# Two-layer gated trunk with differential attention and multi-head latent attention

A Trainium2 kernel in Tile, and a series of changes to it. Each change is traced through the code, then its result is given.

Each of the two layers normalises and transposes the input into `hT` pages, projects it, runs differential attention and latent attention, gates both results and adds the output projection back onto `xs`. Weights stream through a ring: `emit_dma` loads a unit into `raw`, `emit_split` makes the rounded part `hi` on ScalarE and the remainder `lo` on VectorE, and `mm3` sums three matmuls of those parts in a PSUM bank. `group` cuts a projection into pieces, and `mix` runs other items between pieces at points set by costs and a span. Python emits the code in this order, and Tile adds the semaphores that make each read follow the writes emitted before it. Pools with fixed numbers of slots, such as 2 for `raw`, 4 for `whi` and `T`, and 16 for `B`, bound what is live.

## The inputs

The reference program's inputs, by name, type and shape:

~~~text
x: float32 [1, 512, 2048]
norm_g: float32 [2, 2048]
w_in: float32 [2, 2048, 5952]
diff_lambda: float32 [2, 4, 64]
diff_subln_g: float32 [2, 128]
mla_q_norm_g: float32 [2, 512]
mla_w_q_b: float32 [2, 512, 1536]
mla_kv_norm_g: float32 [2, 256]
mla_w_kv_b: float32 [2, 256, 2048]
w_out: float32 [2, 2048, 2048]
rel_bias: float32 [32, 16]
final_norm_g: float32 [2048]
~~~

## The kernel

This version passes the check below. Parts that the changes do not touch are left out, as marked.

~~~python
import math
from contextlib import ExitStack
import numpy as np
import concourse.bass as bass
import concourse.tile as tile
from concourse import mybir
from concourse._compat import with_exitstack
from concourse.masks import make_identity
F32 = mybir.dt.float32
F32R = mybir.dt.float32r
AF = mybir.ActivationFunctionType
ALU = mybir.AluOpType
AX = mybir.AxisListType
P = 128
S = 512
NSB = S // P
D = 2048
KD = D // P
DEPTH = 2
CHUNK = 64
DH = 64
HEADS = 8
NOPE = 128
ROPE = 64
QL = 512
KVL = 256
QH = NOPE + ROPE
BUCKETS = 32
MAX_DIST = 128
MAPS = 16
EPS = 1e-6
NEG = -1e30
LOW = -3.0e38
NVEC = 640
O_DQ, O_DK, O_DV, O_CQ, O_CKV, O_GATE = 0, 1024, 2048, 3072, 3584, 3904
RAW, BUFS = 2, 4
DLAG = (0, 1, 2, 3, 5)
MLAG = (0, 2, 3, 4)
PACE = 1.365
SQ_DVE = (0, 2)
EDGE = ((11, 13, 19, 21), (17, 23, 25, 28))
MIX_NORM = (-0.11, 0.63)
MIX_DIFF = (0.08, 1.0)
MIX_LAST = (0.05, 0.95)
MIX_LAT = (0.09, 0.97)
MIX_QR = (0.4, 1.0)
MIX_MLA = ((0.0, 1.0), (0.03, 1.0), (0.03, 1.0), (0.0, 1.0))
@with_exitstack
def tile_hybrid_trunk(ctx, tc, x, norm_g, w_in, diff_lambda, diff_subln_g, mla_q_norm_g,
                      mla_w_q_b, mla_kv_norm_g, mla_w_kv_b, w_out, rel_bias, final_norm_g,
                      onehot, cos2, sin1, out):
    nc = tc.nc
    x = x[0]
    out = out[0]
    sp = nc.sync
    def pool(name, bufs, space=None):
        kw = {} if space is None else {"space": space}
        return ctx.enter_context(tc.tile_pool(name=name, bufs=bufs, **kw))
    const = pool("const", 1)
    big = pool("big", 16)
    rawp = pool("raw", RAW)
    whip = pool("whi", BUFS)
    wlop = pool("wlo", BUFS)
    vp = pool("v", 2)
    smp = pool("sm", 4)
    ptp = pool("pt", 2)
    bip = pool("bias", 2)
    tp = pool("tmp", 4)
    op = pool("o", 2)
# ... lines 70 to 76 left out
    def B(shape, dtype, name):
        return big.tile(shape, dtype, tag="B", name=name)
    def T(name, pl=None, tag="T"):
        return (pl or tp).tile([P, 512], F32, tag=tag, name=name)
    def stat(name):
        return stp.tile([P, 8], F32, tag="st", name=name)
    def bank(name):
        return at.tile([P, 512], F32, tag="at", name=name)
    def acopy(out, in_, scale=1.0):
        nc.scalar.activation(out, in_, AF.Copy, scale=scale)
    units = []
    def add_unit(srcs, nk, w):
        units.append((srcs, nk, w))
        return len(units) - 1
    def in_units(l, cols, nk):
        w = sum(c for _, c in cols)
        ids = []
        for k0 in range(0, KD, nk):
            n = min(nk, KD - k0)
            srcs, off = [], 0
            for c0, cw in cols:
                srcs.append((off, cw, w_in[l, k0 * P:(k0 + n) * P, c0:c0 + cw].rearrange("(k p) c -> p k c", p=P)))
                off += cw
            ids.append((add_unit(srcs, n, w), k0, n))
        return ids
    def out_units(l, c, kbase):
        ids = []
        for k0 in range(0, 8, 2):
            r0 = (kbase + k0) * P
            src = w_out[l, r0:r0 + 2 * P, c * 512:(c + 1) * 512].rearrange("(k p) c -> p k c", p=P)
            ids.append((add_unit([(0, 512, src)], 2, 512), k0, 2))
        return ids
    def qr_units(l):
        ids = []
        for k0 in range(0, 4, 2):
            srcs = []
            for h in range(HEADS):
                c0 = h * QH + NOPE
                srcs.append((h * ROPE, ROPE, mla_w_q_b[l, k0 * P:(k0 + 2) * P, c0:c0 + ROPE].rearrange("(k p) c -> p k c", p=P)))
            ids.append((add_unit(srcs, 2, 512), k0, 2))
        return ids
    def qn_units(l, j):
        srcs = []
        for t in range(2):
            c0 = (2 * j + t) * QH
            srcs.append((t * NOPE, NOPE, mla_w_q_b[l, :, c0:c0 + NOPE].rearrange("(k p) c -> p k c", p=P)))
        return [(add_unit(srcs, 4, 256), 0, 4)]
    def kv_units(l, j):
        src = mla_w_kv_b[l, :, j * 512:(j + 1) * 512].rearrange("(k p) c -> p k c", p=P)
        return [(add_unit([(0, 512, src)], 2, 512), 0, 2)]
    plan = []
    for l in range(DEPTH):
        g = {}
        g["CQ"] = in_units(l, [(O_CQ, QL)], 2)
        for i in range(4):
            if i:
# ... lines 133 to 135 left out
        g["G", 3] = in_units(l, [(O_GATE + 3 * 256, 256)], 4)
        for c in range(2):
            g["GM", c] = in_units(l, [(O_GATE + 1024 + c * 512, 512)], 2)
        g["CKV"] = in_units(l, [(O_CKV, KVL + ROPE)], 3)
        g["OD", 0] = out_units(l, 0, 0)
        g["QR"] = qr_units(l)
        for j in range(4):
            g["QN", j] = qn_units(l, j)
            g["KV", j] = kv_units(l, j)
            if j:
                g["OD", j] = out_units(l, j, 0)
        for c in range(4):
            g["OM", c] = out_units(l, c, 8)
        plan.append(g)
    ring = {"dma": 0, "split": 0, "done": 0, "cur": 0}
    raws, splits, aside = {}, {}, []
    def emit_dma():
        u = ring["dma"]
        srcs, nk, w = units[u]
        raw = rawp.tile([P, 1024], F32, tag="raw", name="raw")
        view = raw[:, :nk * w].rearrange("p (k w) -> p k w", w=w)
        for off, cw, src in srcs:
            sp.dma_start(out=view[:, :, off:off + cw], in_=src)
        raws[u] = raw
        ring["dma"] += 1
        for _ in range(min(2, len(aside))):
            aside.pop(0)()
    def emit_split():
        u = ring["split"]
        _, nk, w = units[u]
        n = nk * w
        raw = raws.pop(u)
        hi = whip.tile([P, 1024], F32R, tag="whi", name="whi")
        lo = wlop.tile([P, 1024], F32R, tag="wlo", name="wlo")
        nc.scalar.activation(hi[:, :n], raw[:, :n], AF.Copy)
        nc.vector.tensor_tensor(lo[:, :n], raw[:, :n], hi[:, :n].bitcast(F32), op=ALU.subtract)
        splits[u] = (hi[:, :n].rearrange("p (k w) -> p k w", w=w), lo[:, :n].rearrange("p (k w) -> p k w", w=w))
        ring["split"] += 1
    def pump(ahead=2):
        while (ring["split"] < len(units) and ring["split"] - ring["done"] < BUFS
               and ring["split"] <= ring["cur"] + ahead and ring["split"] < ring["dma"]):
            emit_split()
            if ring["dma"] < len(units):
                emit_dma()
    def touch(u, ahead=2):
        ring["cur"] = max(ring["cur"], u)
        pump(ahead)
        return splits[u]
    def finish(u):
        splits.pop(u)
        ring["done"] += 1
    def group(ids, nb, mm, evac, order=None, ahead=2, cost=4):
        banks = {}
        left = {u: nb for u, _, _ in ids}
        seen = dict.fromkeys(range(nb), 0)
        kt = ids[-1][1] + ids[-1][2]
        if order is None:
            order = [(i, b) for i in range(len(ids)) for b in range(nb)]
        def piece(i, b):
            u, k0, n = ids[i]
            hi, lo = touch(u, ahead)
            if b not in banks:
                banks[b] = pj.tile([P, 512], F32, tag="pj", name="pj")
            for k in range(n):
                mm(banks[b], b, hi, lo, k, k0 + k, seen[b] == 0, seen[b] == kt - 1)
                seen[b] += 1
            left[u] -= 1
            if left[u] == 0:
                finish(u)
            if seen[b] == kt:
                evac(b, banks.pop(b))
        return [(ids[i][2] * cost, lambda i=i, b=b: piece(i, b)) for i, b in order]
    def mm3(dst, w, xx, stat_w, first, last):
        (whi, wlo), (xhi, xlo) = w, xx
        if stat_w:
            trio = ((whi, xhi), (whi, xlo), (wlo, xhi))
        else:
            trio = ((xhi, whi), (xlo, whi), (xhi, wlo))
        for t, (a, b) in enumerate(trio):
            nc.tensor.matmul(dst, lhsT=a, rhs=b, start=first and t == 0, stop=last and t == 2)
    def mm_T(act):
        def mm(bk, b, hi, lo, k, kb, first, last):
            c = slice(b * P, (b + 1) * P)
            mm3(bk, (hi[:, k, c], lo[:, k, c]), act(kb), True, first, last)
        return mm
    def mm_S(act, w):
        def mm(bk, b, hi, lo, k, kb, first, last):
            c = slice(b * P, (b + 1) * P)
            ahi, alo = act(kb)
            mm3(bk[:, :w], (hi[:, k, :w], lo[:, k, :w]), (ahi[:, c], alo[:, c]), False, first, last)
        return mm
    later, credit = [], [0.0]
    def run_later(c):
        credit[0] = min(credit[0] + c, 16.0) if later else 0.0
        while later and credit[0] >= later[0][0] * PACE:
            w, it = later.pop(0)
            credit[0] -= w * PACE
            it()
    def flush_later():
        while later:
            later.pop(0)[1]()
    def mix(pieces, items, span=(0.0, 1.0)):
        total = sum(c for c, _ in pieces)
        share = total * (span[1] - span[0]) / max(1e-9, sum(c for c, _ in items))
        items, t, due = list(items), 0.0, total * span[0]
        for c, pc in pieces:
            pc()
            run_later(c)
            t += c
            while items and due + items[0][0] * share * 0.5 <= t:
                w, it = items.pop(0)
                due += w * share
                it()
        for _, it in items:
            it()
    def even(fns):
        return [(1, f) for f in fns]
    def mix_at(pieces, timed):
        timed = list(timed)
        for i, (c, pc) in enumerate(pieces):
            pc()
            run_later(c)
            while timed and timed[0][0] <= i + 1:
                timed.pop(0)[1]()
        return [(n - len(pieces), it) for n, it in timed]
    def pe_t(dst, src):
        nc.tensor.transpose(dst, src, ident)
    def rsqrt(dst, src, n, inv):
        nc.vector.tensor_scalar(out=src, in0=src, scalar1=inv, scalar2=EPS, op0=ALU.mult, op1=ALU.add)
        nc.gpsimd.tensor_tensor(dst, src, mhalf[:, :n], op=ALU.pow)
    with tc.manual_schedule():
        ident = const.tile([P, P], F32, name="ident")
        make_identity(nc, ident)
        mhalf = const.tile([P, 8], F32, name="mhalf")
        nc.gpsimd.memset(mhalf, -0.5)
        xs = {}
        def load_x(src, sb, c):
            if c not in xs:
                xs[c] = B([P, NSB, 512], F32, "xs")
            sp.dma_start(out=xs[c][:, sb, :], in_=src[sb * P:(sb + 1) * P, c * 512:(c + 1) * 512])
        for q in range(4):
            load_x(x, 0, q)
        gsrc = T("gsrc")[:46, :P]
        sp.dma_start(out=gsrc[0:32], in_=norm_g.rearrange("l (k p) -> (l k) p", p=P))
# ... lines 280 to 286 left out
        cosT = const.tile([P, NSB, ROPE], F32, name="cosT")
        sinT = const.tile([P, NSB, ROPE // 2], F32, name="sinT")
        dlam = B([P, DEPTH, 2, 2, DH], F32, "dlam")
        relo = big.tile([BUCKETS, NVEC + MAPS], F32, tag="B", name="oneh")
        oneh, relb = relo[:, :NVEC], relo[:, NVEC:]
        def load_small():
            sp.dma_start(out=relb, in_=rel_bias)
            sp.dma_start(out=oneh, in_=onehot)
            sp.dma_start(out=cosT, in_=cos2.rearrange("(b p) c -> p b c", p=P))
            sp.dma_start(out=sinT, in_=sin1.rearrange("(b p) c -> p b c", p=P))
            sp.dma_start(
                out=dlam.rearrange("p l a b d -> p (l a b d)"),
                in_=diff_lambda.rearrange("l a d -> (l a d)").unsqueeze(0).to_broadcast([P, DEPTH * 4 * DH]),
            )
        gcol = const.tile([P, 46], F32, name="gcol")
        gsub = const.tile([P, DEPTH], F32, name="gsub")
        def setup_gains():
            bk = bank("gbk")
            nc.tensor.transpose(bk[:, :46], gsrc, ident[:46, :46])
            nc.vector.tensor_copy(gcol, bk[:, :46])
            for l in range(DEPTH):
                lam_init = 0.8 - 0.6 * math.exp(-0.3 * l)
                nc.vector.tensor_scalar(out=gsub[:, l:l + 1], in0=gcol[:, 44 + l:45 + l], scalar1=1.0 - lam_init, scalar2=None, op0=ALU.mult)
        def g_norm(l, kb):
            return gcol[:, l * KD + kb:l * KD + kb + 1]
        def g_q(l, kb):
            return gcol[:, 32 + l * 4 + kb:33 + l * 4 + kb]
        def g_kv(l, kb):
            return gcol[:, 40 + l * 2 + kb:41 + l * 2 + kb]
        neglam = const.tile([P, DEPTH], F32, name="neglam")
        def setup_lambda():
            prod = T("lamprod")
            pv = prod[:, :DEPTH * 2 * DH].rearrange("p (l a d) -> p l a d", l=DEPTH, a=2)
            nc.vector.tensor_tensor(pv, dlam[:, :, :, 0, :], dlam[:, :, :, 1, :], op=ALU.mult)
            ls = stat("lams")
            nc.vector.tensor_reduce(out=ls[:, 0:4].rearrange("p (l a) -> p l a", l=DEPTH), in_=pv, op=ALU.add, axis=AX.X)
            nc.scalar.activation(ls[:, 0:4], ls[:, 0:4], AF.Exp)
            for l in range(DEPTH):
                lam_init = 0.8 - 0.6 * math.exp(-0.3 * l)
                nc.vector.scalar_tensor_tensor(
                    out=neglam[:, l:l + 1], in0=ls[:, 2 * l + 1:2 * l + 2], scalar=lam_init,
                    in1=ls[:, 2 * l:2 * l + 1], op0=ALU.subtract, op1=ALU.subtract)
        btab = dr.tile([MAPS, P, NVEC + 1], F32, name="btab")
        vecd = dr.tile([MAPS, NVEC], F32, name="vecd")
        def setup_bias():
            vec = big.tile([MAPS, NVEC], F32, tag="B", name="vec")
            for c0, cw in ((0, 512), (512, NVEC - 512)):
                bk = bank("bvec")
                nc.tensor.matmul(bk[:MAPS, :cw], lhsT=relb, rhs=oneh[:, c0:c0 + cw], start=True, stop=True)
                nc.vector.tensor_copy(vec[:, c0:c0 + cw], bk[:MAPS, :cw])
            sp.dma_start(out=vecd, in_=vec)
            for m in range(MAPS):
                aside.append(lambda m=m: sp.dma_start(out=btab[m, :, 0:NVEC],
                                                      in_=vecd[m].unsqueeze(0).to_broadcast([P, NVEC])))
        def load_bias(h):
            bt = bip.tile([P, 2, 512], F32, tag="bias", name="bt")
            sp.dma_start(out=bt, in_=bass.AP(
                tensor=btab.tensor, offset=btab.offset + 2 * h * P * (NVEC + 1) + P - 1,
                ap=[[NVEC, P], [P * (NVEC + 1), 2], [1, 512]]))
            nc.gpsimd.memset(bt[0:CHUNK, :, 512 - CHUNK:512], NEG)
            return bt
        hT = {}
        def sumsq(ss, col, src, on_dve=False):
            junk = T("junk")
            if on_dve:
                nc.vector.tensor_tensor_reduce(out=junk, in0=src, in1=src, op0=ALU.mult, op1=ALU.add,
                                               scale=1.0, scalar=0.0, accum_out=ss[:, col:col + 1])
            else:
                nc.scalar.activation(junk, src, AF.Square, accum_out=ss[:, col:col + 1])
        def norm_stats(ss):
            tot = stat("tot")
            nc.vector.tensor_reduce(out=tot[:, 0:1], in_=ss[:, 0:4], op=ALU.add, axis=AX.X)
            rs = stat("rs")
            rsqrt(rs[:, 0:1], tot[:, 0:1], 1, 1.0 / D)
            return rs
        def norm_items(l, sb, rs, part):
            bks = {}
            def a(q):
                if sb == 0:
                    hT[l, 0, q] = B([P, 4, S], F32R, "hThi")
                    hT[l, 1, q] = B([P, 4, S], F32R, "hTlo")
                xn = T("xn")
                acopy(xn, xs[q][:, sb, :], scale=rs["rs"][:, 0:1])
                bks[q] = bank("nT")
                for k in range(4):
                    pe_t(bks[q][:, k * P:(k + 1) * P], xn[:, k * P:(k + 1) * P])
                if sb == NSB - 1:
                    xs.pop(q)
            def hl(q):
                return tuple(hT[l, t, q][:, :, sb * P:(sb + 1) * P] for t in range(2))
            def b(q):
                bk = bks.pop(q)
                t = T("nt")
                bks[q] = t.rearrange("p (k s) -> p k s", k=4)
                g4 = gcol[:, l * KD + 4 * q:l * KD + 4 * q + 4].unsqueeze(2).to_broadcast([P, 4, P])
                nc.vector.tensor_tensor(bks[q], bk.rearrange("p (k s) -> p k s", k=4), g4, op=ALU.mult)
                acopy(hl(q)[0], bks[q])
            def c(q):
                hv, lv = hl(q)
                nc.vector.tensor_tensor(lv, bks.pop(q), hv.bitcast(F32), op=ALU.subtract)
            return [lambda f=f, q=q: f(2 * part + q) for f in (a, b, c) for q in range(2)]
        def act_h(l):
            return lambda kb: (hT[l, 0, kb // 4][:, kb % 4, :], hT[l, 1, kb // 4][:, kb % 4, :])
        def transpose_p(qb, st_):
            w = (qb + 1) * P
            bk = bank("pT")
            for kb in range(qb + 1):
                pe_t(bk[:, kb * P:(kb + 1) * P], st_["p"][:, kb * P:(kb + 1) * P])
            st_["pt"] = T("pt", ptp, "pt")
            acopy(st_["pt"][:, :w], bk[:, :w])
        def half(m):
            return slice(m * DH, (m + 1) * DH)
        def split_stack(bk, dst, scale=1.0):
            for m in range(2):
                acopy(dst[half(m), m, :], bk[half(m)], scale=scale)
            for m in range(2):
                nc.vector.scalar_tensor_tensor(
                    out=dst[half(1 - m), m, :], in0=bk[half(m)], scalar=scale, in1=dst[half(m), m, :].bitcast(F32),
                    op0=ALU.mult, op1=ALU.subtract)
        def mm_stack(dst, q, khi, klo, m, first):
            nc.tensor.matmul(dst, lhsT=q[:, m], rhs=khi, start=first, stop=False)
            nc.tensor.matmul(dst, lhsT=q[:, m], rhs=klo, start=False, stop=True)
        def diff_scores(l, hd, qb, bt, st_):
            w = (qb + 1) * P
            mx, sm = stat("mx"), stat("sum")
            s = []
            for m in range(2):
                bk = bank("sc")
                mm_stack(bk[:, :w], hd["qk"][:, 0, :, qb * P:(qb + 1) * P], hd["qk"][:, 1, m, :w], hd["kl"][:, m, :w], m, True)
                sm_t = T("s", smp, "sm")
                nc.vector.tensor_tensor_reduce(
                    out=sm_t[:, :w], in0=bk[:, :w], in1=bt[:, m, 512 - w:512], op0=ALU.add, op1=ALU.max,
                    scale=1.0, scalar=LOW, accum_out=mx[:, m:m + 1])
                s.append(sm_t)
            nc.vector.tensor_scalar(out=mx[:, 2:4], in0=mx[:, 0:2], scalar1=-1.0, scalar2=None, op0=ALU.mult)
            for m in range(2):
                nc.scalar.activation(s[m][:, :w], s[m][:, :w], AF.Exp, bias=mx[:, 2 + m:3 + m], accum_out=sm[:, m:m + 1])
# ... lines 424 to 426 left out
            nc.vector.scalar_tensor_tensor(out=s[0][:, :w], in0=s[1][:, :w], scalar=sm[:, 4:5], in1=s[0][:, :w],
                                           op0=ALU.mult, op1=ALU.add)
            st_["p"], st_["rc"] = s[0], sm[:, 2:3]
        def mla_scores(qk, par, j, rope, qb, st_):
            w = (qb + 1) * P
            scale = QH ** -0.5
            mx, sm = stat("mx"), stat("sum")
            bk = bank("sc")
            q = slice(qb * P, (qb + 1) * P)
            nc.tensor.matmul(bk[:, :w], lhsT=qk[:, par, q], rhs=qk[:, 2 + par, :w], start=True, stop=False)
            mm_stack(bk[:, :w], rope["q", j // 2][:, j % 2, :, q], rope["k"][:, 0, :w], rope["k"][:, 1, :w], par, False)
            nc.vector.memset(bk[0:CHUNK, w - CHUNK:w], NEG)
            nc.vector.tensor_reduce(out=mx[:, 0:1], in_=bk[:, :w], op=ALU.max, axis=AX.X)
            nc.vector.tensor_scalar(out=mx[:, 1:2], in0=mx[:, 0:1], scalar1=-scale, scalar2=None, op0=ALU.mult)
            s = T("s", smp, "sm")
            nc.scalar.activation(s[:, :w], bk[:, :w], AF.Exp, bias=mx[:, 1:2], scale=scale, accum_out=sm[:, 0:1])
            nc.vector.reciprocal(sm[:, 1:2], sm[:, 0:1])
            nc.vector.tensor_scalar(out=s[:, :w], in0=s[:, :w], scalar1=sm[:, 1:2], scalar2=None, op0=ALU.mult)
            st_["p"] = s
        def pipeline(slots, lag):
            steps = []
            for t in range(len(slots) + lag[-1]):
                fns = [slots[t - d][k] for k, d in enumerate(lag) if 0 <= t - d < len(slots) and k < len(slots[t - d])]
                if fns:
                    w = 2 + t % NSB if t < len(slots) else 2
                    steps += [(w / len(fns), f) for f in fns]
            return steps
        biases = {}
        def diff_items(l, i, qk, v, gate):
            slots = []
            for hp in range(2):
                h = 2 * i + hp
                o_ = {}
                for qb in range(NSB):
                    st_ = {}
                    def a(hp=hp, h=h, qb=qb, st_=st_, o_=o_):
                        if qb == 0:
                            if h not in biases:
                                biases[h] = load_bias(h)
                            o_["o"] = T("o", op, "o")
                            o_["ssq"] = stat("ssq")
                            o_["bt"] = biases.pop(h)
                        if qb == 1 and hp == 0:
                            biases[h + 1] = load_bias(h + 1)
                        diff_scores(l, qk[hp], qb, o_["bt"], st_)
                        if qb == NSB - 1:
                            qk.pop(hp)
                    def b(qb=qb, st_=st_):
                        transpose_p(qb, st_)
                    def c(hp=hp, qb=qb, o_=o_, st_=st_):
                        bk = bank("ov")
                        for kb in range(qb + 1):
                            nc.tensor.matmul(bk[:, :P], lhsT=st_["pt"][:, kb * P:(kb + 1) * P],
                                             rhs=v["t"][:, kb, hp * P:(hp + 1) * P], start=kb == 0, stop=kb == qb)
                        acopy(o_["o"][:, qb * P:(qb + 1) * P], bk[:, :P], scale=st_["rc"])
                        nc.scalar.activation(bk[:, :P], bk[:, :P], AF.Square, scale=st_["rc"],
                                             accum_out=o_["ssq"][:, qb:qb + 1])
                    slot = [a, b, c]
                    if qb == NSB - 1:
                        def d1(o_=o_):
                            rs = stat("ors")
                            rsqrt(rs[:, 0:4], o_["ssq"][:, 0:4], 4, 1.0 / (2 * DH))
                            o3 = o_["o"].rearrange("p (b d) -> p b d", b=NSB)
                            nc.vector.tensor_tensor(o3, o3, rs[:, 0:4].unsqueeze(2).to_broadcast([P, NSB, P]), op=ALU.mult)
                        def d2(h=h, o_=o_):
                            bk = bank("oT")
                            for b in range(NSB):
                                pe_t(bk[:, b * P:(b + 1) * P], o_["o"][:, b * P:(b + 1) * P])
                            y = gate(h)
                            nc.vector.scalar_tensor_tensor(out=y, in0=bk, scalar=gsub[:, l:l + 1], in1=y, op0=ALU.mult, op1=ALU.mult)
                        slot += [d1, d2]
                    slots.append(slot)
            return pipeline(slots, DLAG)
        def mla_items(l, j, qk, v, gate, rope):
            slots = []
            for hp in range(2):
                h = 2 * j + hp
                o_ = {}
                for qb in range(NSB):
                    st_ = {}
                    def a(hp=hp, qb=qb, st_=st_):
                        mla_scores(qk["t"], hp, j, rope, qb, st_)
                        if hp == 1 and qb == NSB - 1:
                            qk.pop("t")
                            if j % 2:
                                rope.pop(("q", j // 2))
                    def b(qb=qb, st_=st_):
                        transpose_p(qb, st_)
                    def c(hp=hp, qb=qb, o_=o_, st_=st_):
                        if qb == 0:
                            o_["bk"] = bank("oT")
                        for kb in range(qb + 1):
                            nc.tensor.matmul(o_["bk"][:, qb * P:(qb + 1) * P], lhsT=v["t"][:, kb, hp * P:(hp + 1) * P],
                                             rhs=st_["pt"][:, kb * P:(kb + 1) * P], start=kb == 0, stop=kb == qb)
                    slot = [a, b, c]
                    if qb == NSB - 1:
                        def d(h=h, o_=o_):
                            y = gate(h)
                            nc.vector.tensor_tensor(y, o_.pop("bk"), y, op=ALU.mult)
                        slot.append(d)
                    slots.append(slot)
            return pipeline(slots, MLAG)
        def split_pair(src, dst):
            acopy(dst[:, 0], src)
            nc.vector.tensor_tensor(dst[:, 1], src, dst[:, 0].bitcast(F32), op=ALU.subtract)
        x1 = dr.tile([S, D], F32, name="x1")
        boundary = []
        for l in range(DEPTH):
            g = plan[l]
            ah = act_h(l)
            cqr, ckr = {}, {}
            def evac_cq(b, bk, cqr=cqr):
                if "t" not in cqr:
                    cqr["t"] = B([P, NSB, QL], F32, "cq")
                (nc.vector.tensor_copy if b % 2 else acopy)(cqr["t"][:, b, :], bk)
            def evac_ckv(b, bk, ckr=ckr):
                if "t" not in ckr:
                    ckr["t"] = B([P, NSB, KVL + ROPE], F32, "ckv")
                (nc.vector.tensor_copy if b % 2 else acopy)(ckr["t"][:, b, :], bk[:, :KVL + ROPE])
            nu = len(g["CQ"])
            if l == 0:
                order = [(i, b) for b in range(NSB) for i in range(4)]
                order += [(i, b) for i in range(4, nu) for b in range(NSB)]
                pieces = group(g["CQ"], NSB, mm_S(ah, QL), evac_cq, order, ahead=1)
                def first_stats(sb, rs):
                    ss = stat("ss")
                    for q in range(4):
                        sumsq(ss, q, xs[q][:, sb, :], q in SQ_DVE)
                    rs["rs"] = norm_stats(ss)
                rss = [{} for _ in range(NSB)]
                first_stats(0, rss[0])
                items = norm_items(0, 0, rss[0], 0)
                items[2:2] = [lambda: touch(g["CQ"][0][0], 0), lambda: [load_x(x, 2, q) for q in range(4)]]
                items.insert(0, setup_gains)
                for it in items:
                    it()
                first_stats(1, rss[1])
                items = [lambda: [load_x(x, 3, q) for q in range(4)], load_small]
                for sb in range(1, NSB):
                    items += norm_items(0, sb, rss[sb], 0)
                    if sb + 1 < NSB:
                        items.insert(-2, lambda sb=sb: first_stats(sb + 1, rss[sb + 1]))
                items = even(items)
                for sb in range(NSB):
                    items += [(0.8, it) for it in norm_items(0, sb, rss[sb], 1)]
                items += even([setup_lambda, setup_bias])
                mix(pieces, items, MIX_NORM)
            else:
                order = [(i, b) for pr in ((0, 1), (2, 3)) for i in range(4) for b in pr]
                order += [(i, b) for i in range(4, nu) for b in range(NSB)]
                pieces = group(g["CQ"], NSB, mm_S(ah, QL), evac_cq, order)
                mix_at(pieces, boundary)
            gates = {}
            waiting = {}
            def gate_page(h, gates=gates):
                t = gates.get(h // 4)
                if t is None:
                    t = gates[h // 4] = B([P, 4, S], F32, "gate")
                return t[:, h % 4, :]
            def gate_y(h, gate_page=gate_page, waiting=waiting):
                while waiting.get(h):
                    later.pop(0)[1]()
                return gate_page(h)
            def evac_gate(h0, gate_page=gate_page, waiting=waiting):
                def evac(b, bk):
                    while len(later) > 9:
                        later.pop(0)[1]()
                    pg = gate_page(h0 + b)
                    e = T("ge")
                    nc.scalar.activation(e, bk, AF.Exp, scale=-1.0)
                    acopy(pg, bk)
                    waiting[h0 + b] = 3
                    def recip(c):
                        waiting[h0 + b] -= 1
                        nc.vector.tensor_scalar(out=e[:, c], in0=e[:, c], scalar1=1.0, scalar2=None, op0=ALU.add)
                        nc.vector.reciprocal(e[:, c], e[:, c])
                    def mul():
                        waiting[h0 + b] -= 1
                        nc.vector.tensor_tensor(pg, pg, e, op=ALU.mult)
                    later.extend([(11, lambda: recip(slice(0, 256))), (11, lambda: recip(slice(256, 512))), (4, mul)])
                return evac
            pend = []
            for i in range(4):
                qk, v = {}, {}
                def evac_qk(b, bk, qk=qk):
                    if b < 2:
                        qk[b] = {"qk": B([P, 2, 2, S], F32R, "qk")}
                        split_stack(bk, qk[b]["qk"][:, 0], DH ** -0.5)
                        return
                    hd = qk[b - 2]
                    hd["kl"] = klp.tile([P, 2, S], F32R, tag="kl", name="kl")
                    k = hd["qk"][:, 1]
                    for m in range(2):
                        acopy(k[half(m), m], bk[half(m)])
                    for m in range(2):
                        acopy(k[half(1 - m), m], bk[half(m)])
                        for n in (m, 1 - m):
                            nc.vector.tensor_tensor(hd["kl"][half(n), m], bk[half(m)], k[half(m), m].bitcast(F32), op=ALU.subtract)
                def evac_v(b, bk, v=v):
                    if "t" not in v:
                        v["t"] = vp.tile([P, NSB, 256], F32, tag="v", name="v")
                    (nc.vector.tensor_copy if b % 2 else acopy)(v["t"][:, b, :], bk[:, :256])
                pieces = []
                if i:
                    pieces += group(g["G", i - 1], 2, mm_T(ah), evac_gate(2 * i - 2))
                pieces += group(g["V", i], NSB, mm_S(ah, 256), evac_v, cost=2)
                pieces += group(g["QK", i], 4, mm_T(ah), evac_qk)
                mix(pieces, pend, MIX_DIFF)
                pend = diff_items(l, i, qk, v, gate_y)
            yd, ym = {}, {}
            def split_y(j, y, h0, gates=gates):
                def item():
                    y[j] = B([P, 2, 2, S], F32R, "yhl")
                    h = h0 + 2 * j
                    split_pair(gates[h // 4][:, h % 4:h % 4 + 2, :], y[j])
                return item
# ... lines 643 to 652 left out
            gates.pop(1)
            def load_xc(c, src=x if l == 0 else x1):
                for sb in range(NSB):
                    load_x(src, sb, c)
            load_xc(0)
            def act_y(y):
                return lambda kb: (y[kb // 2][:, 0, kb % 2, :], y[kb // 2][:, 1, kb % 2, :])
            def evac_acc(c):
                def evac(b, bk):
                    a = xs[c][:, b, :]
                    nc.vector.tensor_tensor(a, bk, a, op=ALU.add)
                return evac
            rope, cT = {}, {}
            def lat_stats(l=l, cT=cT, cqr=cqr, ckr=ckr):
# ... lines 667 to 685 left out
                for t in range(2):
                    nc.vector.tensor_tensor(o4[:, :, t, 0:hf], a3[:, :, 0:hf], b3[:, :, 0:hf], op=ALU.subtract)
                    nc.vector.tensor_tensor(o4[:, :, t, hf:], a3[:, :, hf:], b3[:, :, hf:], op=ALU.add)
                cT["kr"] = o2
            def lat_scale(sb, cT=cT, cqr=cqr, ckr=ckr):
                acopy(cqr["t"][:, sb, :], cqr["t"][:, sb, :], scale=cT["rs"][:, sb:sb + 1])
                kv = ckr["t"][:, sb, :KVL]
                nc.vector.tensor_scalar(out=kv, in0=kv, scalar1=cT["rs"][:, 4 + sb:5 + sb], scalar2=None, op0=ALU.mult)
            def lat_kr(cT=cT, rope=rope):
                bk = bank("krT")
                for sb in range(NSB):
                    pe_t(bk[:, sb * P:(sb + 1) * P], cT["kr"][:, sb * P:(sb + 1) * P])
                rope["k"] = krp.tile([P, 2, S], F32R, tag="kr", name="krT")
                acopy(rope["k"][:, 0], bk)
                nc.vector.tensor_tensor(rope["k"][:, 1], bk, rope["k"][:, 0].bitcast(F32), op=ALU.subtract)
            def lat_T(r, l=l, cT=cT, cqr=cqr, ckr=ckr):
                bk = bank("cT")
                src = cqr["t"] if r < 4 else ckr["t"]
                rr = r % 4
                for sb in range(NSB):
# ... lines 706 to 709 left out
                if r == 4:
                    cT["kv"] = B([P, 2, 2, S], F32R, "ckvhl")
                hi = cT["q", 0][:, rr, :] if r < 4 else cT["kv"][:, 0, rr, :]
                lo = cT["q", 1][:, rr, :] if r < 4 else cT["kv"][:, 1, rr, :]
                gg = g_q(l, rr) if r < 4 else g_kv(l, rr)
                acopy(hi, bk, scale=gg)
                nc.vector.scalar_tensor_tensor(out=lo, in0=bk, scalar=gg, in1=hi.bitcast(F32), op0=ALU.mult, op1=ALU.subtract)
            items = [lat_stats] + [lambda sb=sb: lat_scale(sb) for sb in range(NSB)]
# ... lines 718 to 742 left out
            def qr_T(pair, qrr=qrr, rope=rope):
                bk = bank("qrT")
                for sb in range(NSB):
                    pe_t(bk[:, sb * P:(sb + 1) * P], qrr["t"][:, sb, pair * P:(pair + 1) * P])
                if pair % 2 == 0:
                    rope["q", pair // 2] = B([P, 2, 2, S], F32R, "qrT")
                split_stack(bk, rope["q", pair // 2][:, pair % 2])
                if pair == 3:
                    qrr.clear()
            mix(group(g["QR"], NSB, mm_S(act_cq, 512), evac_qr), [])
            def mla_proj(j, qk, v):
                def evac_qn(b, bk):
                    if "t" not in qk:
                        qk["t"] = B([P, 4, S], F32, "qkm")
                    (nc.vector.tensor_copy if b % 2 else acopy)(qk["t"][:, b, :], bk)
                def mm_kv(bk, b, hi, lo, k, kb, first, last):
                    c = slice(b * 256, b * 256 + NOPE)
                    mm3(bk, (hi[:, k, c], lo[:, k, c]), act_kv(kb), True, first, last)
                def evac_kn(b, bk):
                    (nc.vector.tensor_copy if b % 2 else acopy)(qk["t"][:, 2 + b, :], bk)
# ... lines 763 to 765 left out
                def kv_piece(b):
                    hi, lo = touch(u)
                    if b < 2:
                        bk = pj.tile([P, 512], F32, tag="pj", name="pj")
# ... lines 770 to 774 left out
                    if sb % 2 == 0:
                        banks[0] = pj.tile([P, 512], F32, tag="pj", name="pj")
# ... lines 777 to 784 left out
                    if "t" not in v:
                        v["t"] = vp.tile([P, NSB, 256], F32, tag="v", name="vm")
# ... lines 787 to 790 left out
            def out_pieces(key, y, evac, ahead=2):
                return group(g[key], NSB, mm_S(act_y(y), 512), evac, ahead=ahead)
# ... lines 793 to 813 left out
            def evac_om(c, l=l, ss_acc=ss_acc, fg=fg):
                def evac(b, bk):
                    a = xs[c][:, b, :]
                    nc.vector.tensor_tensor(a, bk, a, op=ALU.add)
                    if c == 0:
                        ss_acc[b] = keep.tile([P, 8], F32, tag="ssx", name="ssx")
                    sumsq(ss_acc[b], c, a)
                    if l + 1 < DEPTH:
                        if b == NSB - 1:
                            sp.dma_start(out=x1[:, c * 512:(c + 1) * 512].rearrange("(b p) c -> p b c", p=P), in_=xs[c])
                    else:
                        nc.vector.tensor_tensor(a, a, fg["t"][:, c * 512:(c + 1) * 512], op=ALU.mult)
# ... lines 826 to 835 left out
            rss = [{} for _ in range(NSB)]
            def stats(sb, l=l, ss_acc=ss_acc, rss=rss):
                rss[sb]["rs"] = norm_stats(ss_acc[sb])
            if l + 1 < DEPTH:
# ... lines 840 to 849 left out
            else:
                order = [(i, b) for i in range(4) for b in (0, 1)] + [(i, b) for b in (2, 3) for i in range(4)]
                pieces = group(g["OM", 3], NSB, mm_S(act_y(ym), 512), evac_om(3), order, ahead=3)
                def final(sb, rss=rss):
                    for q in range(4):
                        c = slice(q * 512, (q + 1) * 512)
                        v = xs[q][:, sb, :]
                        rs = rss[sb]["rs"][:, 0:1]
                        if q % 2:
                            acopy(v, v, scale=rs)
                        else:
                            nc.vector.tensor_scalar(out=v, in0=v, scalar1=rs, scalar2=None, op0=ALU.mult)
                        sp.dma_start(out=out[sb * P:(sb + 1) * P, c], in_=v)
# ... lines 863 to 869 left out
def bucket_table():
    rel = np.arange(NVEC) - (S - 1)
    nb = BUCKETS // 2
    exact = nb // 2
    n = np.abs(rel)
    nf = np.maximum(n, 1).astype(np.float32)
    ratio = np.log(nf / np.float32(exact)) / np.float32(math.log(MAX_DIST / exact)) * np.float32(nb - exact)
    large = np.minimum(exact + ratio.astype(np.int32), nb - 1)
    bucket = (rel > 0) * nb + np.where(n < exact, n, large)
    return (np.arange(BUCKETS)[:, None] == bucket[None, :]).astype(np.float32)
def rope_tables():
    pos = np.arange(S, dtype=np.float32)
    inv = np.float32(10000.0) ** (-np.arange(0, ROPE, 2, dtype=np.float32) / np.float32(ROPE))
    ang = pos[:, None] * inv.astype(np.float32)[None, :]
    cos, sin = np.cos(ang).astype(np.float32), np.sin(ang).astype(np.float32)
    return np.concatenate([cos, cos], axis=1), sin
_INS = ['x', 'norm_g', 'w_in', 'diff_lambda', 'diff_subln_g', 'mla_q_norm_g', 'mla_w_q_b',
        'mla_kv_norm_g', 'mla_w_kv_b', 'w_out', 'rel_bias', 'final_norm_g']
def kernel(**inputs):
# ... lines 889 to 894 left out
    args = [nc.dram_tensor(n, a.shape, mybir.dt.from_np(a.dtype), kind="ExternalInput").ap() for n, a in arrays.items()]
    shape = inputs["x"].shape
    args.append(nc.dram_tensor("out_0", shape, F32, kind="ExternalOutput").ap())
# ... lines 898 to 902 left out
~~~

## The check

Each version is built for the chip and then run in the instruction-level simulator with its race detector on. The run must end, and the outputs must be finite and agree with the reference within bounds. A version can fail by a data race (a PSUM bank conflict among them), a semaphore race, a deadlock, NaN or inf, wrong values, a read of memory that it has not written, or a refusal by the build. The simulator fills memory that was never written with NaN and refuses most reads of bytes that still belong to an earlier tile. Tile gives a tile its slot at its first write; tiles of one tag take their slots in the order in which the code first writes them, while other ready work may be reordered; a deadlock over slots is found when the kernel is built.

## Change 1, to the kernel above

This one passes the check and is taken as given; a later change starts from it.

~~~diff
--- before.py
+++ after.py
@@ -160,7 +160,7 @@
         ring["dma"] += 1
         for _ in range(min(2, len(aside))):
             aside.pop(0)()
-    def emit_split():
+    def emit_split(hold=None):
         u = ring["split"]
         _, nk, w = units[u]
         n = nk * w
@@ -168,7 +168,12 @@
         hi = whip.tile([P, 1024], F32R, tag="whi", name="whi")
         lo = wlop.tile([P, 1024], F32R, tag="wlo", name="wlo")
         nc.scalar.activation(hi[:, :n], raw[:, :n], AF.Copy)
-        nc.vector.tensor_tensor(lo[:, :n], raw[:, :n], hi[:, :n].bitcast(F32), op=ALU.subtract)
+        def low():
+            nc.vector.tensor_tensor(lo[:, :n], raw[:, :n], hi[:, :n].bitcast(F32), op=ALU.subtract)
+        if hold is None:
+            low()
+        else:
+            hold.append(low)
         splits[u] = (hi[:, :n].rearrange("p (k w) -> p k w", w=w), lo[:, :n].rearrange("p (k w) -> p k w", w=w))
         ring["split"] += 1
     def pump(ahead=2):
~~~

## Change 2, on top of change 1

~~~diff
--- before.py
+++ after.py
@@ -39,7 +39,7 @@
 PACE = 1.365
 SQ_DVE = (0, 2)
 EDGE = ((11, 13, 19, 21), (17, 23, 25, 28))
-MIX_NORM = (-0.11, 0.63)
+MIX_NORM = (0.0, 0.55)
 MIX_DIFF = (0.08, 1.0)
 MIX_LAST = (0.05, 0.95)
 MIX_LAT = (0.09, 0.97)
@@ -560,18 +560,43 @@
                     rs["rs"] = norm_stats(ss)
                 rss = [{} for _ in range(NSB)]
                 first_stats(0, rss[0])
-                items = norm_items(0, 0, rss[0], 0)
-                items[2:2] = [lambda: touch(g["CQ"][0][0], 0), lambda: [load_x(x, 2, q) for q in range(4)]]
-                items.insert(0, setup_gains)
-                for it in items:
-                    it()
+                setup_gains()
+                held = []
+                halves = [norm_items(0, sb, rss[sb], 0) for sb in range(NSB)]
+                def do(items):
+                    for it in items:
+                        it()
+                def nxt(n):
+                    do(pc for _, pc in pieces[:n])
+                    del pieces[:n]
+                do(halves[0][:2])
+                emit_split()
+                emit_dma()
+                emit_split(held)
+                do(halves[0][2:])
+                do(held)
+                for q in range(4):
+                    load_x(x, 2, q)
+                emit_dma()
+                nxt(1)
                 first_stats(1, rss[1])
-                items = [lambda: [load_x(x, 3, q) for q in range(4)], load_small]
-                for sb in range(1, NSB):
-                    items += norm_items(0, sb, rss[sb], 0)
-                    if sb + 1 < NSB:
-                        items.insert(-2, lambda sb=sb: first_stats(sb + 1, rss[sb + 1]))
-                items = even(items)
+                for q in range(4):
+                    load_x(x, 3, q)
+                nxt(1)
+                do(halves[1][:2])
+                first_stats(2, rss[2])
+                nxt(1)
+                do(halves[1][2:])
+                load_small()
+                do(halves[2][:2])
+                nxt(2)
+                first_stats(3, rss[3])
+                do(halves[2][2:])
+                nxt(2)
+                do(halves[3][:2])
+                nxt(2)
+                do(halves[3][2:])
+                items = []
                 for sb in range(NSB):
                     items += [(0.8, it) for it in norm_items(0, sb, rss[sb], 1)]
                 items += even([setup_lambda, setup_bias])
~~~

The change writes out the start of layer 0 as a fixed sequence of splits, loads, pieces and first-half `norm_items`, and leaves the second halves to `mix` under a new `MIX_NORM`. Two things are to be checked: whether the held `low` fills its `lo` before any piece reads it, and whether every `hT` block is written before the piece in `pieces` that reads it.

`emit_split()` splits unit 0 with `hold` None, and its `low` runs at once. `emit_split(held)` leaves the `low` of unit 1 in `held`, and `do(held)` stands before the first `nxt(1)`. Unit 1 is first read by the second `nxt(1)`, and later units come through `pump`, so every `lo` precedes its matmuls.

The 32 `CQ` pieces cost 8 each. The `nxt` calls take nine, leaving 23 with a total of 184. Seven of these finish units 0 to 3 on `hT` pages 0 and 1; then unit 4 reads page 2 for `b` = 0 to 3. The items weigh 24 × 0.8 + 2 = 21.2, so one norm item spans 0.8 × 184 × 0.55 / 21.2 = 3.82, and item k runs once 3.82k + 1.91 <= `t`.

The piece of unit 4 with `b` = 3 is the eleventh and starts at `t` = 80, when items 0 to 20 have run. Block `sb` = 3 is items 18 to 23. Item 20 is `b(2)`, which fills `hThi`; item 22 is `c(2)`, which fills `hTlo` and needs `t` >= 85.9. The second matmul of `mm3` takes that unwritten `hTlo` block as `lhsT`.

Verdict: it reads memory that it has not written, or goes out of bounds.

Result: the version read memory that it had not written, or went out of bounds.

~~~text
RuntimeError: Attempt to read data for sbuf tensor hTlo_402 (id: 83) accessed memory that's uninitialized
~~~

## Change 3, to the kernel above

~~~diff
--- before.py
+++ after.py
@@ -473,7 +473,7 @@
                             qk.pop(hp)
                     def b(qb=qb, st_=st_):
                         transpose_p(qb, st_)
-                    def c(hp=hp, qb=qb, o_=o_, st_=st_):
+                    def c(h=h, qb=qb, o_=o_, st_=st_):
                         bk = bank("ov")
                         for kb in range(qb + 1):
                             nc.tensor.matmul(bk[:, :P], lhsT=st_["pt"][:, kb * P:(kb + 1) * P],
~~~

The change replaces the default argument `hp=hp` of `c` in `diff_items` with `h=h` and leaves the body of `c` as it is. Two things are to be checked: whether the `hp` that selects columns of `v["t"]` is the slot's own when `c` runs, and whether `o_` and `st_` in `c` belong to that same slot.

The body of `c` selects `v["t"][:, kb, hp * P:(hp + 1) * P]`. With `h=h` in the signature, `hp` is no longer a local of `c` but the loop variable of `diff_items`, looked up when `c` is called. `diff_items` only collects the slots and ends with `return pipeline(slots, DLAG)`; the functions are called afterwards, by `mix(pieces, pend, MIX_DIFF)` in the next pass or, for the last `i`, after the loop. By then `for hp in range(2)` has ended with `hp` = 1, so all eight `c` read columns 128 to 255. The new default `h` is not used in the body.

`o_` and `st_` are still bound as defaults. `st_` is made for each `qb` and `o_` for each `hp`, so a slot of head 2i uses its own `pt` and `rc` and stores into its own `o`. Its probabilities, however, multiply the values of head 2i + 1. Those columns were written by `evac_v`, so the numbers are finite. Four of the eight slots of each `i`, that is heads 0, 2, 4 and 6, pass on wrong results, through `d2` into their gate pages.

Verdict: it gives wrong values.

Result: the version gave wrong values.

~~~text
output 0 (1, 512, 2048): relative error 9.931e-01 (under 2e-2 is asked for); farthest at (0, 118, 716): -6.774079322814941 for 6.775137901306152
~~~

## Change 4, to the kernel above

~~~diff
--- before.py
+++ after.py
@@ -39,7 +39,7 @@
 PACE = 1.365
 SQ_DVE = (0, 2)
 EDGE = ((11, 13, 19, 21), (17, 23, 25, 28))
-MIX_NORM = (-0.11, 0.63)
+MIX_NORM = (0.0, 0.55)
 MIX_DIFF = (0.08, 1.0)
 MIX_LAST = (0.05, 0.95)
 MIX_LAT = (0.09, 0.97)
~~~

The change sets `MIX_NORM` to `(0.0, 0.55)`, which moves the points at which `mix` runs the layer-0 items between the `CQ` pieces. Two things are to be checked: whether each `hT` block is written by `norm_items` before the piece that reads it, and whether the new order of first writes lets every `xs`, `T` and `bank` slot be released in time.

The 32 `CQ` pieces cost 8 each, 256 in all, and the items weigh 22 + 19.2 + 2 = 43.2. One unit of weight spans 256 × 0.55 / 43.2 = 3.26, starting from 0. In the first half the `c(0)` of blocks 1, 2 and 3 are items 7, 14 and 20, which run once `t` reaches 24.4, 47.3 and 66.8; the pieces of unit 0 for `b` = 1, 2 and 3 start at 32, 64 and 96. In the second half the `c(2)` of blocks 0 to 3 run by 83.4, 99.1, 114.7 and 130.4; the pieces of unit 4 start at 128, 136, 144 and 152. Each block is written first.

The span moves items against pieces and never against one another. Across items at most two `nt` tiles live, from `b` to `c`, and `first_stats` between them needs one `junk` at a time, within four `T` slots. The banks from `a` to `b` come from `at`, while pieces use `pj`. Tag `B` holds four `xs`, `dlam`, `relo`, eight `hT` and `vec`; `cq`, the sixteenth, is first written at `t` = 224, after the last item. Sixteen slots suffice.

Verdict: it passes the check.

Result: the version passed the check.

## Change 5, on top of change 4

~~~diff
--- before.py
+++ after.py
@@ -39,7 +39,7 @@
 PACE = 1.365
 SQ_DVE = (0, 2)
 EDGE = ((11, 13, 19, 21), (17, 23, 25, 28))
-MIX_NORM = (0.0, 0.55)
+MIX_NORM = (-0.03, 0.46)
 MIX_DIFF = (0.08, 1.0)
 MIX_LAST = (0.05, 0.95)
 MIX_LAT = (0.09, 0.97)
@@ -160,7 +160,7 @@
         ring["dma"] += 1
         for _ in range(min(2, len(aside))):
             aside.pop(0)()
-    def emit_split():
+    def emit_split(hold=None):
         u = ring["split"]
         _, nk, w = units[u]
         n = nk * w
@@ -555,18 +555,43 @@
                     rs["rs"] = norm_stats(ss)
                 rss = [{} for _ in range(NSB)]
                 first_stats(0, rss[0])
-                items = norm_items(0, 0, rss[0], 0)
-                items[2:2] = [lambda: touch(g["CQ"][0][0], 0), lambda: [load_x(x, 2, q) for q in range(4)]]
-                items.insert(0, setup_gains)
-                for it in items:
-                    it()
+                setup_gains()
+                held = []
+                halves = [norm_items(0, sb, rss[sb], 0) for sb in range(NSB)]
+                def do(items):
+                    for it in items:
+                        it()
+                def nxt(n):
+                    do(pc for _, pc in pieces[:n])
+                    del pieces[:n]
+                do(halves[0][:2])
+                emit_split()
+                emit_dma()
+                emit_split(held)
+                do(halves[0][2:])
+                do(held)
+                for q in range(4):
+                    load_x(x, 2, q)
+                emit_dma()
+                nxt(1)
                 first_stats(1, rss[1])
-                items = [lambda: [load_x(x, 3, q) for q in range(4)], load_small]
-                for sb in range(1, NSB):
-                    items += norm_items(0, sb, rss[sb], 0)
-                    if sb + 1 < NSB:
-                        items.insert(-2, lambda sb=sb: first_stats(sb + 1, rss[sb + 1]))
-                items = even(items)
+                for q in range(4):
+                    load_x(x, 3, q)
+                nxt(1)
+                do(halves[1][:2])
+                first_stats(2, rss[2])
+                nxt(1)
+                do(halves[1][2:])
+                load_small()
+                do(halves[2][:2])
+                nxt(2)
+                first_stats(3, rss[3])
+                do(halves[2][2:])
+                nxt(2)
+                do(halves[3][:2])
+                nxt(2)
+                do(halves[3][2:])
+                items = []
                 for sb in range(NSB):
                     items += [(0.8, it) for it in norm_items(0, sb, rss[sb], 1)]
                 items += even([setup_lambda, setup_bias])
~~~

The change writes out the start of layer 0 as a fixed sequence, gives `emit_split` a parameter `hold` that its body does not use, and sets `MIX_NORM` to `(-0.03, 0.46)`. Two things are to be checked: whether `mix` runs the second-half `norm_items` before the pieces that read their `hT` blocks, and whether the `lo` of the unit split with `held` is written before its first matmul.

The `nxt` calls take nine of the 32 pieces. The first piece of `b` = 1 stands behind `halves[1][2:]`, the first of `b` = 2 behind `halves[2][2:]`, and all of `b` = 3 behind `halves[3][2:]`, so pages 0 and 1 are written in time. The 23 pieces left cost 184. With a weight of 21.2, one norm item spans 0.8 × 184 × 0.49 / 21.2 = 3.40, starting from -5.52, so item k runs once 3.40k - 3.82 <= `t`. The `c(2)` of blocks 0 to 3 are items 4, 10, 16 and 22 and run by 9.8, 30.2, 50.6 and 71.0. The pieces of unit 4, which read page 2, start at 56, 64, 72 and 80. Page 3 is complete by 74.4, and unit 6 first reads it at 120.

The body of `emit_split` emits the VectorE subtraction into `lo` directly after `hi`, whatever `hold` is. `held` stays empty and `do(held)` loops zero times. The `lo` of unit 1 is thus emitted before `splits[u]` is set, and its first matmul stands in the second `nxt(1)`.

Verdict: it passes the check.

Result: the version passed the check.

## Change 6, on top of change 5

~~~diff
--- before.py
+++ after.py
@@ -39,7 +39,7 @@
 PACE = 1.365
 SQ_DVE = (0, 2)
 EDGE = ((11, 13, 19, 21), (17, 23, 25, 28))
-MIX_NORM = (-0.03, 0.46)
+MIX_NORM = (-0.11, 0.63)
 MIX_DIFF = (0.08, 1.0)
 MIX_LAST = (0.05, 0.95)
 MIX_LAT = (0.09, 0.97)
@@ -168,7 +168,12 @@
         hi = whip.tile([P, 1024], F32R, tag="whi", name="whi")
         lo = wlop.tile([P, 1024], F32R, tag="wlo", name="wlo")
         nc.scalar.activation(hi[:, :n], raw[:, :n], AF.Copy)
-        nc.vector.tensor_tensor(lo[:, :n], raw[:, :n], hi[:, :n].bitcast(F32), op=ALU.subtract)
+        def low():
+            nc.vector.tensor_tensor(lo[:, :n], raw[:, :n], hi[:, :n].bitcast(F32), op=ALU.subtract)
+        if hold is None:
+            low()
+        else:
+            hold.append(low)
         splits[u] = (hi[:, :n].rearrange("p (k w) -> p k w", w=w), lo[:, :n].rearrange("p (k w) -> p k w", w=w))
         ring["split"] += 1
     def pump(ahead=2):
~~~

The change sets `MIX_NORM` to `(-0.11, 0.63)` and makes `emit_split` append the subtraction that fills `lo` to `hold` when a list is passed. Two things are to be checked: whether `do(held)` fills that `lo` before a piece reads it and before its `raw` slot is needed again, and whether `mix` runs the remaining `norm_items` before the pieces that read their `hT` blocks.

`emit_split(held)` appends the `low` of unit 1 to `held`. `do(held)` follows `do(halves[0][2:])` and stands before the first `nxt(1)`, whose piece uses unit 0; unit 1 is first read in the second. The next `emit_dma()` also stands after `do(held)`, so the `raw` slot of unit 1 is asked for only when its last reader has been emitted.

After nine pieces in `nxt`, 23 pieces of cost 8 remain, 184 in all, against a weight of 24 × 0.8 + 2 = 21.2. One norm item spans 0.8 × 184 × 0.74 / 21.2 = 5.14, starting from -20.24, so item k runs once 5.14k - 17.67 <= `t`. Unit 4 reads page 2 in the eighth to eleventh pieces, which start at 56, 64, 72 and 80. The `c(2)` of blocks 0, 1 and 2 run by 2.9, 33.7 and 64.5.

Block 3 is items 18 to 23. At `t` = 80 only its two `a` items have run; item 20, the `b(2)` that fills `hThi`, needs 85.1. The first matmul of `mm3` then takes that unwritten `hThi` block as `lhsT`.

Verdict: it reads memory that it has not written, or goes out of bounds.

Result: the version read memory that it had not written, or went out of bounds.

~~~text
RuntimeError: Attempt to read data for sbuf tensor hThi_401 (id: 82) accessed memory that's uninitialized
~~~
